# A change to a kernel

A Trainium2 kernel in raw Bass. Each change is traced through the code before it is run; then its result is given, and at the end why.

## The inputs

From the reference program:

~~~python
D_MODEL = 1024
BATCH = 1
SEQ = 512
DEPTH = 4
DEC_BATCH = 8
DEC_SEQ = 1
PAST_LEN = 256
PAGE_SIZE = 128
N_MIXERS = 3
POOL_WINDOWS = (2, 4, 8, 16)
N_POOL_GROUPS = len(POOL_WINDOWS)
POOL_GROUP = D_MODEL // N_POOL_GROUPS
POOL_HIST = max(POOL_WINDOWS) - 1
CONV_WIDTH = 31
CONV_HIST = CONV_WIDTH - 1
N_HEADS = 8
HEAD_DIM = D_MODEL // N_HEADS
QK_DIM = HEAD_DIM // 2
D_FF = -(-8 * D_MODEL // (3 * 256)) * 256
QBLOCK = 128
NORM_EPS = 1e-6
MASK_VALUE = -1e30
N_POOL_LAYERS = len(range(0, DEPTH, N_MIXERS))
N_CONV_LAYERS = len(range(1, DEPTH, N_MIXERS))
N_ATTN_LAYERS = len(range(2, DEPTH, N_MIXERS))
kernel_name = "pool_conv_diffattn_hybrid_step"
~~~

The reference program's inputs, by name, type and shape:

~~~text
x_prompt: float32 [1, 512, 1024]
x_sample: float32 [8, 1, 1024]
state_pool: float32 [2, 8, 15, 1024]
state_conv: float32 [1, 8, 30, 1024]
cache_k: float32 [1, 20, 128, 8, 2, 64]
cache_v: float32 [1, 20, 128, 8, 128]
page_table: int32 [8, 2]
norm_mix: float32 [4, 1024]
norm_ffn: float32 [4, 1024]
pool_w: float32 [2, 4, 256, 256]
pool_scale: float32 [2, 1024]
conv_w_in: float32 [1, 1024, 2048]
conv_b_in: float32 [1, 2048]
conv_dw: float32 [1, 31, 1024]
conv_dw_b: float32 [1, 1024]
conv_ln_g: float32 [1, 1024]
conv_ln_b: float32 [1, 1024]
conv_w_out: float32 [1, 1024, 1024]
conv_b_out: float32 [1, 1024]
attn_w_qkv: float32 [1, 1024, 3072]
attn_q_norm: float32 [1, 64]
attn_k_norm: float32 [1, 64]
attn_lq1: float32 [1, 64]
attn_lk1: float32 [1, 64]
attn_lq2: float32 [1, 64]
attn_lk2: float32 [1, 64]
attn_subln: float32 [1, 128]
attn_w_o: float32 [1, 1024, 1024]
ffn_w_gate: float32 [4, 1024, 2816]
ffn_w_up: float32 [4, 1024, 2816]
ffn_w_down: float32 [4, 2816, 1024]
~~~

## The kernel

This version passes the check below. Parts that the changes do not touch are left out, as marked.

~~~python
import math
from contextlib import ExitStack
import numpy as np
import concourse.bass as bass
from concourse import mybir
F32 = mybir.dt.float32
F32R = mybir.dt.float32r
I32 = mybir.dt.int32
ALU = mybir.AluOpType
ACT = mybir.ActivationFunctionType
AX = mybir.AxisListType
P = 128
D = 1024
KT = D // P
# ... lines 15 to 20 stand in the diff
PAST, PAGE = 256, 128
WINDOWS = (2, 4, 8, 16)
# ... lines 23 to 28 left out
FH = 11
PLAIN = 4
PAIRS_OF = (range(0, FH - PLAIN), range(FH - PLAIN, 2 * FH - PLAIN))
PAIRS = 2 * FH - PLAIN
LOADS, DOWN, DOWN_M = [], [], []
# ... lines 34 to 47 left out
UNIT, TILE = {}, {}
_u = _m = 0
for _name, _units, _tiles in ORDER:
    UNIT[_name], TILE[_name] = _u, _m
    _u, _m = _u + _units, _m + _tiles
UNITS = _u
V_MIX, V_FFN, V_PSCALE, V_BIN, V_DWB, V_LNG, V_LNB, V_BOUT, V_DW, V_QN, V_KN, V_SUB = (
# ... lines 55 to 62 left out
    return 32 * (b % 4) + HEADS * (b // 4) + h
KEY_BANKS = DEC * HEADS // 2
# ... lines 65 to 70 stand in the diff
    def __add__(self, k):
        return At(self.start + k, self.step, self.i)
    @property
    def v(self):
        return self.start if self.i is None else self.i * self.step + self.start
    def slot(self, depth):
        assert self.step % depth == 0
        return self.start % depth
    def turn(self, depth):
        assert self.step % depth == 0
        return At(self.start // depth, self.step // depth, self.i)
def raw_of(n):
    off = 0
    for layer in range(4):
# ... lines 85 to 92 left out
def tile_of(t, m):
    if m.i is None:
        return t[:, m.start, :]
    return t[:, bass.ds(m.v, 1), :].rearrange("p o c -> p (o c)")
# ... lines 97 to 135 left out
def trunk_step(nc, x_prompt, x_sample, state_pool, state_conv, cache_k, cache_v, page_table,
# ... lines 137 to 143 left out
    with ctx:
        place = [16512]
        def fixed(name, shape, dt=F32):
            t = nc.alloc_sbuf_tensor_at(name, shape, dt, offset=place[0])
            place[0] += (4 * int(np.prod(shape[1:])) + 31) // 32 * 32
            return t
        def overlay(start):
            at = [start]
            def take(name, shape, dt=F32):
                t = nc.alloc_sbuf_tensor_at(name, shape, dt, offset=at[0])
                at[0] += (4 * int(np.prod(shape[1:])) + 31) // 32 * 32
                take.end = at[0]
                return t
# ... lines 157 to 164 stand in the diff
        sqacc = fixed("sqacc", [P, T])
        sq = fixed("sq", [P, 2, T])
        raw = fixed("raw", [P, 4, 1024])
        w_hi = [fixed(f"w_hi{s}", [P, 1024], F32R) for s in range(2)]
        w_lo = [fixed(f"w_lo{s}", [P, 1024], F32R) for s in range(2)]
        const = fixed("const", [P, N_CONST])
        vec = fixed("vec", [P, 379])
        avg = fixed("avg", [P, P])
# ... lines 173 to 178 left out
        lam_tmp = fixed("lam_tmp", [P, QK + 4])
        stage_at = place[0]
        stage = fixed("stage", [P, D])
        temps_at = place[0]
        take = overlay(temps_at)
        g_buf = take("g_buf", [P, 2, T])
        sg_buf = take("sg_buf", [P, 2, T])
        u_buf = take("u_buf", [P, T])
# ... lines 187 to 195 stand in the diff
        xt = take("xt", [P, 3, 4, HALF])
        xt_hi = take("xt_hi", [P, 3, 4, HALF], F32R)
        block0 = take("block0", [P, 2, 512], F32R)
        xn0_lo = nc.alloc_sbuf_tensor_at("xn0_lo", [P, KT, HALF], F32R, offset=xt_at - 2 * 4 * KT * HALF)
        xt_lo = nc.alloc_sbuf_tensor_at("xt_lo", [P, 3, 4, HALF], F32R, offset=xt_at)
        arena_end = arena_at + 2 * 4 * FT * T
        assert take.end <= arena_end
        early = [nc.alloc_sbuf_tensor_at(f"early{n}", [P, 2, 512], F32R, offset=arena_at + (5 + 2 * n) * 4 * T) for n in range(2)]
        take = overlay(h_lo_at + 5 * 4 * T)
# ... lines 205 to 207 left out
        take = overlay(xin_at)
# ... lines 209 to 213 left out
        take = overlay(stage_at)
        w_sum = take("w_sum", [P, 4, 512])
        begun = [take(f"begun{n}", [P, HALF]) for n in range(3)]
        with_t1 = take("with_t1", [P, HALF])
        silu2 = take("silu2", [P, T])
        gate_n = nc.alloc_sbuf_tensor_at("gate_n", [P, T], F32, offset=stage_at + 4 * 4 * 512)
        up2, h2 = (take(n, [P, T]) for n in ("up2", "h2"))
        up_1 = up2[:, HALF:T]
        assert take.end <= arena_at
        assert arena_end <= nc.sbuf_usable_end
        assert 4 * 4 * D <= arena_at - stage_at
# ... lines 225 to 232 stand in the diff
        gain_rows = take("gain_rows", [P, D])
# ... lines 234 to 252 left out
        take = overlay(mixer_at)
# ... lines 254 to 266 left out
        take = overlay(arena_at)
# ... lines 268 to 274 left out
        act_in = g_buf
        gate_s = sg_buf
        take = overlay(temps_at)
# ... lines 278 to 280 left out
        take = overlay(mixer_at)
# ... lines 282 to 302 left out
        take = overlay(head_at)
# ... lines 304 to 308 left out
        take = overlay(temps_at)
# ... lines 310 to 316 left out
        take = overlay(xin_at)
# ... lines 318 to 321 left out
        take = overlay(arena_at)
# ... lines 323 to 330 left out
        acc = nc.alloc_psum_tensor("acc", [P, 4, 512], F32)
# ... lines 332 to 335 left out
        def sem(name):
            return ctx.enter_context(nc.semaphore(name))
        landed = [sem(f"landed{s}") for s in range(4)]
# ... lines 339 to 345 stand in the diff
        tp_full, tp_taken = sem("tp_full"), sem("tp_taken")
# ... lines 347 to 390 left out
        XS = ((xn0, xn0_hi, xn0_lo, slice(0, 4)), (xn0, xn0_hi, xn0_lo, slice(4, 8)), (xt, xt_hi, xt_lo, 1),
              (xt, xt_hi, xt_lo, 0), (xt, xt_hi, xt_lo, 2))
        XS = [(own[:, k], hi[:, k], lo[:, k]) for own, hi, lo, k in XS]
# ... lines 394 to 412 left out
        def halves(t):
            return t.rearrange("p (h c) -> p h c", h=2)
# ... lines 415 to 421 left out
        def _(sp):
            def into_raw(slot, src, cols):
                sp.dma_start(raw[:, slot, 0:cols].rearrange("p (k c) -> p k c", c=src.shape[-1]), src).then_inc(landed[slot], 16)
# ... lines 425 to 433 left out
            def load_ffn(layer):
# ... lines 435 to 438 left out
                def down_tile(half, d):
                    k0, k1 = ((0, 6), (6, FH))[d % 2]
# ... lines 441 to 469 left out
            def shifted(j):
# ... lines 471 to 474 left out
                for f in range(16 if j < 3 else BY_SP):
                    to, src = shift(j, f)
                    sp.dma_start(to, src).then_inc(glu_in[j % 2], 16)
            table = [[None, None] for b in range(DEC)]
            for i in range(KT):
                for half in range(2):
                    table[i][half] = sp.value_load(page_table[i:i + 1, half:half + 1], min_val=0, max_val=cache_k.shape[1] - 1)
                    load(At(UNIT["conv_in"] + 2 * i + half), tiles(conv_w_in[0], 0, KT, slice(half * D + i * P, half * D + (i + 1) * P)))
                if i == 0:
                    sp.wait_ge(units_done, UNIT["conv_in"])
# ... lines 485 to 493 left out
                load(At(UNIT["conv_out"] + i), tiles(conv_w_out[0], 0, KT, slice(i * P, (i + 1) * P)))
# ... lines 495 to 497 left out
            def page(dst, cache, b, landed_sem):
                for j in range(2):
                    sp.dma_start(dst[:, j, :], cache[0, bass.ds(table[b][j], 1)].rearrange("o p h d -> p (o h d)")).then_inc(landed_sem, 16)
            ck = cache_k.rearrange("l n p h c d -> l n p h (c d)")
            for h in range(HEADS):
                for j in range(3):
                    load(At(UNIT["qkv"] + 3 * h + j), tiles(attn_w_qkv[0], 0, KT, slice(j * D + h * P, j * D + (h + 1) * P)))
                if h == 0:
                    sp.wait_ge(units_done, UNIT["qkv"])
# ... lines 507 to 510 left out
                load(At(UNIT["w_o"] + i), tiles(attn_w_o[0], 0, KT, slice(i * P, (i + 1) * P)))
            sp.wait_ge(units_done, UNIT["w_o"])
# ... lines 513 to 515 left out
            sp.wait_ge(split_lo, UNIT["w_o"] + 2)
# ... lines 517 to 529 left out
                load(At(UNIT["w_o"] + i), tiles(attn_w_o[0], 0, KT, slice(i * P, (i + 1) * P)))
# ... lines 531 to 536 left out
            tb = TP["end"] + 2 * (KT - 1)
# ... lines 538 to 542 left out
            sp.wait_ge(last_stored, 32)
            sp.wait_ge(moved, 48)
# ... lines 545 to 569 stand in the diff
                pe.wait_ge(rstd_ready, r)
                for h in range(2):
                    last = pe.matmul(pair[:, h, 0:HALF], avg[:], sqacc[:, h * HALF:(h + 1) * HALF], start=True, stop=True)
                last.then_inc(mean_ready, 1)
            def first_unit(n, m, r, xi):
                def before(k):
# ... lines 576 to 582 stand in the diff
                if b >= 2:
                    pe.wait_ge(tp_taken, b - 1)
                to = bank[b % 2]
                for cols, src in parts:
                    rows_n, cols_n = src.shape[0], src.shape[-1]
                    last = pe.transpose(to[0:cols_n, cols:cols + rows_n], src, ident[0:rows_n, 0:rows_n])
# ... lines 589 to 602 left out
            def pool(q):
# ... lines 604 to 622 left out
                def group(g):
# ... lines 624 to 626 left out
                    for mt in range(2):
                        m = At(m0 + 2 * g + mt)
                        if m.start >= 2:
                            pe.wait_ge(evacuated, m.start - 1)
                        elif q == 0:
# ... lines 632 to 638 stand in the diff
                    pe.wait_ge(bands_in, 32)
                    pe.wait_ge(evacuated, m0 - 1)
# ... lines 641 to 643 left out
                    turn_tile(2, TILE["ffn2"], KT - 1)
# ... lines 645 to 704 left out
                last.then_inc(tp_full, 1)
            def ffn(layer):
# ... lines 707 to 713 stand in the diff
                    hi, lo = block_w(J - PAIRS * layer, b)
                    _, x_hi, x_lo = XS[b]
                    for k in range(4):
                        cols = slice(k * P, (k + 1) * P)
                        for t, (w, v) in enumerate(((hi, x_hi), (hi, x_lo), (lo, x_hi))):
# ... lines 719 to 721 left out
                def seven_blocks(j, tiles_done):
                    J = PAIRS * layer + j
                    if j >= 2:
                        pe.wait_ge(h_ready, FT * layer + PLAIN + j - 1)
# ... lines 726 to 731 left out
                    pe.wait_ge(evacuated, tiles_done)
# ... lines 733 to 742 left out
                def down(half, i):
                    for c in range(4):
                        d, m = at(u + DOWN[half] + 2 * c, 8, i), at(m0 + DOWN_M[half] + c, 4, i)
# ... lines 746 to 752 stand in the diff
                    for j in PAIRS_OF[half]:
                        seven_blocks(j, m0 + DOWN_M[half])
# ... lines 755 to 762 left out
            def turn_tile(layer, m0, m):
                pe.wait_ge(evacuated, m0 + DOWN_M[1] + m + 1)
# ... lines 765 to 771 left out
            def stacked(j, to):
# ... lines 773 to 776 left out
                for r in range(ROUNDS):
                    rows = P if r < ROUNDS - 1 else 32 * (SHIFTS - 1)
                    for c in range(4):
                        last = pe.matmul(to[32 * c:32 * c + 32, :], diag_z[j % 3][0:rows, r, c, :],
                                         glu_z[j % 2][0:rows, c, SHIFTS * r:SHIFTS * r + SEQ], start=r == 0, stop=r == ROUNDS - 1)
                last.then_inc(tile_stacked, 1)
            def conv_mixer():
                u, m0 = UNIT["conv_in"], TILE["conv_in"]
                for i in range(KT):
                    for half in range(2):
                        n = 2 * i + half
# ... lines 788 to 794 stand in the diff
                        if n == 14:
# ... lines 796 to 842 left out
                pe.wait_ge(evacuated, m0)
                assert u % 2 == 0 and m0 % 2 == 0
                for k in range(KT + 2):
                    for i, t in ((0, k), (1, k - 2)):
                        if 0 <= t < KT:
                            if i == 0:
# ... lines 849 to 866 stand in the diff
                def stats(i):
# ... lines 868 to 925 left out
                def turn_keys(n0, n1):
                    for n in range(n0, n1):
                        b, p = divmod(n, 4)
                        if n == 0:
                            pe.wait_ge(evacuated, TILE["w_o"])
# ... lines 931 to 960 left out
                def step_of(h, j, mid, end):
# ... lines 962 to 964 left out
                    elif h < HEADS:
# ... lines 966 to 972 stand in the diff
                def if_head(g, do, *piece):
                    if 0 <= g < HEADS:
                        do(g, *piece)
                for h in range(HEADS + 2):
# ... lines 977 to 983 left out
                    def end():
# ... lines 985 to 996 left out
                    def end():
# ... lines 998 to 1010 left out
                    def end():
# ... lines 1012 to 1052 left out
                def half_unit(i, h):
                    n, m = At(UNIT["w_o"] + i), At(TILE["w_o"] + i)
                    for k in range(KT):
                        if (i, h, k) == (1, 0, 4):
                            pe.wait_ge(os_scaled, 1)
# ... lines 1058 to 1064 stand in the diff
                for i in range(2):
                    half_unit(i, 0)
                pe.wait_ge(mix_lo_ok, MIX["attn"] + 1 + HEADS)
# ... lines 1068 to 1074 stand in the diff
            batch(0, [(k * DEC, xs_rows[:, k * P:(k + 1) * P]) for k in range(KT)])
# ... lines 1076 to 1078 left out
            for k in range(4):
                start_tile(1 + k, k, acc[:, k, :], 0)
# ... lines 1081 to 1089 left out
        def _(act):
# ... lines 1091 to 1095 left out
            def split(n, cols=1024):
                q = raw_of(n)
                act.wait_ge(landed[q.slot(4)], (q.turn(4).v + 1) * 16)
                if n.start >= 2:
                    act.wait_ge(units_done, (n + -1).v)
                act.activation(w_hi[n.slot(2)][:, 0:cols], raw[:, q.slot(4), 0:cols], ACT.Copy).then_inc(split_hi, 1)
            def squares(r, m, c):
                if r > 1 or m.start >= 2:
                    act.wait_ge(sq_added, m.v + (8 * r - 9))
                act.activation(sq[:, c % 2, :], tile_of(x, m), ACT.Square).then_inc(sq_ready, 1)
            def updated(r, tile0, m, c, gain):
                act.wait_ge(evacuated, (m + (tile0 + 1)).v)
                squares(r, m, c)
                if gain is not None:
                    g = vec[:, gain + m.start:gain + m.start + 1] if m.i is None else vec[:, bass.ds((m + gain).v, 1)]
                    act.activation(tile_of(xin_hi, m), tile_of(x, m), ACT.Copy, scale=g).then_inc(xin_hi_ok, 1)
            def token_scale(r):
                act.wait_ge(mean_ready, r)
                step(act.activation(halves(lnb[:]), pair[:, :, 0:HALF], ACT.Ln, bias=eps[:]))
                act.activation(rstd[:], lnb[:], ACT.Exp, scale=-0.5).then_inc(rstd_ready, 1)
            def take_batch(b, dst, src):
                act.wait_ge(tp_full, b + 1)
                act.activation(dst, src, ACT.Copy).then_inc(tp_taken, 1)
            def pool(q):
# ... lines 1120 to 1130 left out
                def high_next(m):
                    act.wait_ge(evacuated, TILE[f"pool{q}"] + m + 1)
                    g = V_FFN + 24 * q + m
                    act.activation(xin_hi[:, m, :], x[:, m, :], ACT.Copy, scale=vec[:, g:g + 1]).then_inc(xin_hi_ok, 1)
# ... lines 1135 to 1171 left out
                act.activation(mix_hi[:, :, SEQ:T], smp_diff[:], ACT.Copy).then_inc(mix_hi_ok, 1)
# ... lines 1173 to 1200 left out
            def ffn(layer):
# ... lines 1202 to 1210 left out
                def x_high(b):
# ... lines 1212 to 1214 left out
                    own, hi, _ = XS[b]
                    act.activation(hi, own, ACT.Copy).then_inc(xs_hi_ok, 1)
                def high(j, b):
                    q, J = raw_of_pair(layer, j), PAIRS * layer + j
                    if b < 2:
                        act.wait_ge(landed[q.slot(4)], (q.turn(4).v + 1) * 16)
                    elif b == 6:
                        act.wait_ge(landed[(q + 1).slot(4)], ((q + 1).turn(4).v + 1) * 16)
# ... lines 1223 to 1225 left out
                def h_high(f):
                    act.wait_ge(h_ready, FT * layer + f + 1)
                    act.activation(h_hi[:, f % FH, :], h2[:], ACT.Copy).then_inc(h_hi_ok, 1)
# ... lines 1229 to 1350 left out
            def conv_mixer():
# ... lines 1352 to 1395 left out
                for f in range(BY_SP, 16):
                    to, src = shift(3, f)
# ... lines 1398 to 1409 left out
                for k in range(KT):
# ... lines 1411 to 1414 left out
                    act.activation(mix_hi[:, k, :], conv[:, k, :], ACT.Copy).then_inc(mix_hi_ok, 1)
# ... lines 1416 to 1418 left out
            def attention():
                u, m0 = UNIT["qkv"], TILE["qkv"]
                token_scale(4)
                def norm(i, dst):
                    act.wait_ge(nrm_ready, i + 1)
                    act.activation(halves(dst[:]), pair[:, :, 0:HALF], ACT.Ln, bias=eps[:]).then_inc(nrm_ln, 1)
                    act.wait_ge(nrm_ln, i + 1)
                    act.activation(dst[:], dst[:], ACT.Exp, scale=-0.5).then_inc(nrm_exp, 1)
                def square(i, src, m):
                    act.wait_ge(evacuated, m + 1)
# ... lines 1429 to 1451 left out
                def take_head(h):
# ... lines 1453 to 1455 left out
                    act.activation(mix_hi[:, h, 0:SEQ], acc[:, TURN_BANK[h], :], ACT.Copy, scale=sub_gain[:]).then_inc(mix_hi_ok, 1)
                for h in range(HEADS + 2):
# ... lines 1458 to 1461 left out
                    if 1 <= h <= HEADS:
# ... lines 1463 to 1465 left out
                        for j, to in enumerate((k_tok, v_tok)):
                            act.activation(to[:, g % 2], pair[:, j, :].rearrange("p (b c) -> p b c", b=4), ACT.Copy).then_inc(t_taken, 1)
# ... lines 1468 to 1558 left out
        def _(dve):
# ... lines 1560 to 1564 left out
            def split(n, cols=1024):
                dve.wait_ge(split_hi, (n + 1).v)
                if n.start >= 2:
                    dve.wait_ge(units_done, (n + -1).v)
                dve.tensor_tensor(w_lo[n.slot(2)][:, 0:cols], raw[:, raw_of(n).slot(4), 0:cols],
# ... lines 1570 to 1576 stand in the diff
                dve.scalar_tensor_tensor(tile_of(xin_lo, m), tile_of(x, m), g, tile_of(xin_hi, m).bitcast(F32),
                                         ALU.mult, ALU.subtract).then_inc(xin_lo_ok, 1)
            def pool(q):
                u, m0, mix = UNIT[f"pool{q}"], TILE[f"pool{q}"], MIX[f"pool{q}"]
                gain = V_MIX + 24 * q
                band = POOL_IN[q][3]
                def low(m):
                    dve.wait_ge(mix_hi_ok, mix + m + 1 + (m > 1))
                    dve.scalar_tensor_tensor(mix_lo[:, m, 0:SEQ], pair[:, m % 2, :], vec[:, gain + m:gain + m + 1],
                                             mix_hi[:, m, 0:SEQ].bitcast(F32), ALU.mult, ALU.subtract).then_inc(mix_lo_ok, 1)
                def update(m):
                    if m % 4 == 3:
                        dve.wait_ge(units_done, u + m // 4 + 1)
                    else:
                        dve.wait_ge(tile_done, 6 * q + 3 * (m // 4) + m % 4 + 1)
# ... lines 1592 to 1598 stand in the diff
                def state_rows(q):
                    dve.wait_ge(gains_in[q], 32)
                    x_tok, xs_tok, _, _, out = POOL_IN[q]
                    for here, rows, col in ((slice(96, P), x_tok[96:P, 3, :], 3), (slice(0, DEC), xs_tok[:], 4)):
# ... lines 1603 to 1608 left out
                if q == 0:
                    for b in range(2, 4):
                        dve.wait_ge(rows_in[b], 16)
                        dve.tensor_tensor_reduce(out=ss_junk[:, b, :], in0=x_rows[:, b, :], in1=x_rows[:, b, :], scale=1.0, scalar=0.0,
                                                 op0=ALU.mult, op1=ALU.add, accum_out=tok[:, SS + b:SS + b + 1]).then_inc(ss_ready, 1)
# ... lines 1614 to 1623 left out
                if q:
                    dve.wait_ge(tp_taken, TP["end"])
# ... lines 1626 to 1684 left out
            def ffn(layer):
# ... lines 1686 to 1697 left out
                def x_low(b):
# ... lines 1699 to 1701 left out
                    own, hi, lo = XS[b]
                    dve.tensor_tensor(lo, own, hi.bitcast(F32), ALU.subtract).then_inc(xs_lo_ok, 1)
                def w_sum_2(j):
                    q, J = raw_of_pair(layer, j), PAIRS * layer + j
                    gate, up = (raw[:, (q + g).slot(4), :] for g in range(2))
                    for g in range(2):
                        dve.wait_ge(landed[(q + g).slot(4)], ((q + g).turn(4).v + 1) * 16)
                    if J:
                        dve.wait_ge(blk_lo, 7 * J - 2)
                    dve.tensor_tensor(w_sum[:, 0, :], up[:, 0:512], up[:, 512:1024], ALU.add).then_inc(w_summed, 1)
# ... lines 1712 to 1714 left out
                def w_sum_4(j):
# ... lines 1716 to 1719 left out
                    dve.tensor_tensor(w_sum[:, 3, :], raw[:, q.slot(4), 512:1024], w_sum[:, 1, :], ALU.subtract).then_inc(w_summed, 1)
                def low(j, b):
                    dve.wait_ge(blk_hi, 7 * (PAIRS * layer + j) + b + 1)
                    hi, lo = block_w(j, b)
                    dve.tensor_tensor(lo, block_of(b, raw_of_pair(layer, j)), hi.bitcast(F32), ALU.subtract).then_inc(blk_lo, 1)
                def h_low(f):
                    dve.wait_ge(h_hi_ok, FT * layer + f + 1)
                    dve.tensor_tensor(h_lo[:, f % FH, :], h2[:], h_hi[:, f % FH, :].bitcast(F32), ALU.subtract).then_inc(h_lo_ok, 1)
                for c in range(PLAIN):
                    n, f = At(u + 2 * c), FT * layer + c
                    if c + 1 == PLAIN:
                        w_sum_2(0)
                        w_sum_4(0)
# ... lines 1733 to 1739 stand in the diff
                        for b in range(4):
                            low(0, b)
# ... lines 1742 to 1744 left out
                    if c + 2 == PLAIN:
                        x_low(1)
                        x_low(2)
                    if c == 1:
                        dve.wait_ge(x_scaled, layer + 1)
                        dve.wait_ge(stored, 16 * STORED[("pool0", "conv", "attn", "pool1")[layer]])
                        for to, a, b, made in ((xt[:, 0], xn1[:, 0:4], xn0[:, 0:4], 0), (xt[:, 1], xn1[:, 4:8], xt[:, 0], 1),
                                         (xt3[:], xn0[:, 4:8], xt[:, 1], 2), (xt[:, 2], xn1[:, 4:8], xn1[:, 0:4], 0)):
                            if made:
# ... lines 1754 to 1760 stand in the diff
                        for b in (5, 6):
                            x_low(b)
                            low(0, b)
                    dve.wait_ge(sg_ready, f + 1)
                    dve.wait_ge(evacuated, m0 + 2 * c + 2)
                    dve.tensor_tensor(h2[:], up2[:], silu2[:], ALU.mult).then_inc(h_ready, 1)
                    if c + 1 < PLAIN:
# ... lines 1768 to 1779 left out
                def join(j, ahead, last):
                    J, f = PAIRS * layer + j, PLAIN + j
                    gate_0, only_t1, gate_1 = (block_bank(J, b) for b in (1, 3, 5))
                    for b in range(7):
                        dve.wait_ge(blk_done, 7 * J + b + 1)
                        if b == 1:
                            dve.wait_ge(begun_ok, 3 * J + 1)
                            dve.wait_ge(h_ready, FT * layer + f)
                            dve.tensor_tensor(silu2[:, 0:HALF], gate_0, begun[0][:], ALU.add).then_inc(joined, 1)
                        if b == 3:
                            dve.wait_ge(begun_ok, 3 * J + 2)
                            dve.tensor_tensor(with_t1[:], only_t1, begun[1][:], ALU.add).then_inc(joined, 1)
                        if b == 4:
                            dve.wait_ge(begun_ok, 3 * J + 3)
                            dve.tensor_tensor(up_1, only_t1, begun[2][:], ALU.add).then_inc(joined, 1)
                        if b == 5:
                            dve.wait_ge(joined, 4 * J + 2)
                            dve.tensor_tensor(silu2[:, HALF:T], gate_1, with_t1[:], ALU.add).then_inc(joined, 1)
                        if b == 6:
# ... lines 1799 to 1801 left out
                            dve.tensor_tensor(h2[:, 0:HALF], block_bank(J, 6), silu2[:, 0:HALF], ALU.mult).then_inc(h_ready, 1)
# ... lines 1803 to 1812 left out
                def down_first():
                    for c in range(KT):
# ... lines 1815 to 1818 left out
                        else:
                            w_sum_2(j)
                            w_sum_4(j)
# ... lines 1822 to 1828 stand in the diff
                            for b in (5, 6):
                                low(j, b)
                            w_sum_2(j + 1)
                def down(i):
                    for c in range(4):
                        n, m = at(u + DOWN[1] + 2 * c, 8, i), at(c, 4, i)
                        last = i != 0 and c == 3 if layer >= 2 else False
# ... lines 1836 to 1843 stand in the diff
                                dve.wait_ge(sq_ready, 48)
                                dve.wait_ge(sq_added, 47)
                                dve.tensor_tensor(sqacc[:], sqacc[:], sq[:, 1, :], ALU.add).then_inc(sq_added, 1)
# ... lines 1847 to 1868 left out
            def conv_mixer():
# ... lines 1870 to 1879 left out
                def taps(f0, f1):
                    for f in range(f0, f1):
# ... lines 1882 to 1888 left out
                        else:
                            ins = dve.scalar_tensor_tensor(out, glu[:, i, w:w + SEQ], tap, tap_sum, ALU.mult, ALU.add)
# ... lines 1891 to 1894 left out
                for i in range(KT):
                    n = At(u + 2 * i)
# ... lines 1897 to 1908 stand in the diff
                    dve.scalar_tensor_tensor(glu[:, i, HIST_C:HIST_C + T], act_in[:, 0, :], vec[:, V_BIN + i:V_BIN + i + 1],
                                             gate_s[:, i % 2, :], ALU.add, ALU.mult).then_inc(glu_ready, 1)
# ... lines 1911 to 1916 left out
                dve.tensor_tensor(sq[:, 1, 0:SEQ], conv[:, 0, 0:SEQ], conv[:, 1, 0:SEQ], ALU.add).then_inc(conv_summed, 1)
                dve.wait_ge(conv_summed, 1)
                dve.tensor_tensor(sq[:, 1, 0:SEQ], sq[:, 1, 0:SEQ], conv[:, 3, 0:SEQ], ALU.add).then_inc(conv_summed, 1)
# ... lines 1920 to 1925 left out
                dve.tensor_tensor(conv[:, k, SEQ:T], conv[:, k, SEQ:T], sample_bias(k), ALU.add).then_inc(conv_s_ready, 1)
# ... lines 1927 to 1929 left out
                dve.tensor_tensor(conv[:, k, SEQ:T], conv[:, k, SEQ:T], sample_bias(k), ALU.add).then_inc(conv_s_ready, 1)
                dve.wait_ge(conv_s_ready, 2)
                dve.tensor_tensor(sq[:, 1, SEQ:T], conv[:, 0, SEQ:T], conv[:, 1, SEQ:T], ALU.add).then_inc(conv_summed, 1)
                dve.wait_ge(conv_summed, 3)
                dve.tensor_tensor(sq[:, 1, SEQ:T], sq[:, 1, SEQ:T], conv[:, 3, SEQ:T], ALU.add).then_inc(conv_summed, 1)
                dve.wait_ge(cmean, 1)
                for k in range(KT):
                    dve.tensor_tensor(halves(conv[:, k, :]), halves(conv[:, k, :]), acc[:, 0:2, 0:HALF], ALU.subtract).then_inc(cent, 1)
                dve.wait_ge(crstd, 1)
                for j in range(KT + 2):
                    if j < KT:
                        dve.tensor_tensor(glu[:, j, 0:T], conv[:, j, :], sq[:, 0, :], ALU.mult).then_inc(cnorm, 1)
                    if j >= 2:
                        k = j - 2
                        dve.wait_ge(mix_hi_ok, MIX["conv"] + k + 1)
                        dve.tensor_tensor(mix_lo[:, k, :], conv[:, k, :], mix_hi[:, k, :].bitcast(F32), ALU.subtract).then_inc(mix_lo_ok, 1)
# ... lines 1946 to 1953 stand in the diff
                u, m0 = UNIT["qkv"], TILE["qkv"]
                dve.wait_ge(rstd_ready, 5)
                def project(h, j, dst):
                    n = At(u + 3 * h + j)
                    dve.wait_ge(units_done, (n + 1).v)
                    if h:
                        if j < 2:
                            dve.wait_ge(qkn_ready, 2 * h)
# ... lines 1962 to 1968 stand in the diff
                    dve.wait_ge(bias_ready, g + 1)
# ... lines 1970 to 2122 left out
                for t in range(2):
                    here = slice(SEQ + 4 * t, SEQ + 4 * t + 4)
                    ins = dve.scalar_tensor_tensor(mix_lo[:, :, here],
                                                   bank7[:, 0:R].rearrange("p (g u h) -> p u h g", g=4, u=4)[:, t], sub_gain[:],
                                                   mix_hi[:, :, here].bitcast(F32), ALU.mult, ALU.subtract)
                ins.then_inc(mix_lo_ok, 1)
# ... lines 2129 to 2135 stand in the diff
            ffn(0)
            conv_mixer()
            ffn(1)
            attention()
            ffn(2)
            pool(1)
            ffn(3)
        @block.gpsimd
        def _(pool_e):
            def add_squares(r):
                for m in range(KT - (r == 6)):
# ... lines 2147 to 2151 left out
                    else:
                        pool_e.wait_ge(sq_added, 8 * r + m - 8)
                        pool_e.tensor_tensor(sqacc[:], sqacc[:], sq[:, m % 2, :], ALU.add).then_inc(sq_added, 1)
# ... lines 2155 to 2159 left out
            def state_rows(q):
                out = POOL_IN[q][4]
                if q:
                    pool_e.wait_ge(units_done, UNIT["pool1"])
# ... lines 2164 to 2197 left out
            for q in range(2):
# ... lines 2199 to 2211 left out
                for t, i in enumerate(POOL_TILES):
                    out = conv[:, i, 0:SEQ]
                    for w in range(1, TAPS):
# ... lines 2215 to 2225 left out
                        pool_e.tensor_tensor(out, out, prod_p[:, p % 3, :], ALU.add).then_inc(prod_added, 1)
# ... lines 2227 to 2237 left out
                def save(dst, h, src):
                    to = dst[:].rearrange("p (g u h) -> p h u g", g=4, u=4)
                    pool_e.tensor_copy(to[:, h, 0:2, :], src[:, SEQ:T].rearrange("p (u g) -> p u g", u=2)).then_inc(saved_s, 1)
# ... lines 2241 to 2243 left out
                pool_e.wait_ge(units_done, UNIT["qkv"])
                for h in range(HEADS + 1):
                    if h < HEADS:
                        if h >= 2:
                            pool_e.wait_ge(s_taken, 3 * (h - 1))
                        pool_e.tensor_scalar(bias_h[:, h % 2, :], const[:, C_DIST:C_DIST + SEQ], 2.0 ** -(h + 1) / SCALE, 0.0,
                                             ALU.mult, ALU.add).then_inc(bias_ready, 1)
                        pool_e.wait_ge(evacuated, TILE["qkv"] + 3 * h + 3)
# ... lines 2252 to 2315 left out
~~~

## The check

Each version is built for the chip and then run in the instruction-level simulator with its race detector on. The run must end, and the outputs must be finite and agree with the reference within bounds. A version can fail by a data race, a semaphore race, a deadlock, NaN or inf, wrong values, a read of memory that it has not written, or a refusal by the build. The simulator fills memory that was never written with NaN and refuses most reads of bytes that still belong to an earlier tile.

## Change 1, to the kernel above

~~~diff
--- before.py
+++ after.py
@@ -15,6 +15,9 @@
 SEQ, DEC = 512, 8
 T = SEQ + DEC
 HALF = T // 2
+BANK = 512
+FIRST = 282
+REST = T - FIRST
 FF = 2816
 FT = FF // P
 HEADS, QK = 8, 64
@@ -65,6 +68,10 @@
 TURN_BANK = (0, 1, 2, 0, 1, 2, 3, 1)
 def key_takes(n):
     return n // 3 + 1 if n % 3 == 2 else 2 * (n // 3) + n % 3 + 1
+ONE_PIECE = {TILE[f"ffn{layer}"] + j for layer in range(4) for j in range(2 * PLAIN)}
+ONE_PIECE |= {TILE["conv_in"] + j for j in range(2 * KT)} | {TILE["qkv"] + j for j in range(3 * HEADS)} | {TILE["conv_out"]}
+def folds_to(m):
+    return sum(1 for t in range(m + 1) if t not in ONE_PIECE)
 class At:
     def __init__(self, start, step=0, i=None):
         self.start, self.step, self.i = start, step, i
@@ -157,8 +164,8 @@
             return take
         x = fixed("x", [P, KT, T])
         xin_at = place[0]
-        xin_hi = fixed("xin_hi", [P, KT, T], F32R)
-        xin_lo = fixed("xin_lo", [P, KT, T], F32R)
+        xin = fixed("xin", [P, 2, KT, T], F32R)
+        xin_hi, xin_lo = xin[:, 0], xin[:, 1]
         rstd_at = place[0]
         rstd = fixed("rstd", [P, T])
         lnb = fixed("lnb", [P, T])
@@ -187,9 +194,9 @@
         h_buf = take("h_buf", [P, 2, T])
         arena_at = take.end
         take = overlay(arena_at)
-        h_hi = take("h_hi", [P, FH, T], F32R)
-        h_lo_at = take.end
-        h_lo = take("h_lo", [P, FH, T], F32R)
+        h_lo_at = arena_at + 4 * FH * T
+        h_both = take("h_both", [P, 2, FH, T], F32R)
+        h_hi, h_lo = h_both[:, 0], h_both[:, 1]
         xn0 = take("xn0", [P, KT, HALF])
         xn0_hi = take("xn0_hi", [P, KT, HALF], F32R)
         xt_at = take.end
@@ -225,8 +232,8 @@
         ident = const[:, C_ID:C_ID + P]
         blk = const[:, C_BLK:C_BLK + P]
         take = overlay(arena_at)
-        mix_hi = take("mix_hi", [P, KT, T], F32R)
-        mix_lo = take("mix_lo", [P, KT, T], F32R)
+        mix_both = take("mix_both", [P, 2, KT, T], F32R)
+        mix_hi, mix_lo = mix_both[:, 0], mix_both[:, 1]
         mixer_at = take.end
         take = overlay(mixer_at)
         band_s = take("band_s", [P, 4, 4, BAND])
@@ -339,7 +346,7 @@
         split_hi, split_lo = sem("split_hi"), sem("split_lo")
         units_done = sem("units_done")
         tile_done = sem("tile_done")
-        evacuated = sem("evacuated")
+        evacuated, folded = sem("evacuated"), sem("folded")
         sq_ready, sq_added = sem("sq_ready"), sem("sq_added")
         mean_ready, rstd_ready = sem("mean_ready"), sem("rstd_ready")
         xin_hi_ok, xin_lo_ok = sem("xin_hi_ok"), sem("xin_lo_ok")
@@ -545,25 +552,37 @@
             sp.wait_ge(stored, 16 * STORED["end"])
         @block.tensor
         def _(pe):
-            def half_products(m, h, w_tile, s, k_hi, k_lo, start, stop):
-                b = 2 * m.slot(2) + h
-                for t, (w, v) in enumerate(((w_hi[s], k_hi), (w_hi[s], k_lo), (w_lo[s], k_hi))):
-                    last = pe.matmul(acc[:, b, 0:HALF], w[:, w_tile * P:(w_tile + 1) * P],
-                                     v[:, h * HALF:(h + 1) * HALF],
-                                     start=start and t == 0, stop=stop and t == 2)
-                return last
-            def tile_products(m, w_tile, s, k_hi, k_lo, start, stop):
-                for h in range(2):
-                    last = half_products(m, h, w_tile, s, k_hi, k_lo, start, stop)
-                return last
-            def unit(n, m, hi, lo, k0=0, k1=KT, kn_=KT, before=None):
+            PARTS = (slice(0, FIRST), slice(FIRST, T))
+            def part_of(h):
+                return acc[:, 0, BANK - FIRST:BANK] if h == 0 else acc[:, 1, 0:REST]
+            def first_part(m, w_tile, s, both, start, stop):
+                to = acc[:, 2 * m.slot(2), BANK - FIRST:BANK]
+                w = slice(w_tile * P, (w_tile + 1) * P)
+                pe.matmul(to, w_hi[s][:, w], both[:, 0, 0:FIRST], start=start, stop=False)
+                pe.matmul(to, w_hi[s][:, w], both[:, 1, 0:FIRST], start=False, stop=False)
+                return pe.matmul(to, w_lo[s][:, w], both[:, 0, 0:FIRST], start=False, stop=stop)
+            def second_part(m, w_tile, s, both, start, stop):
+                to = acc[:, 2 * m.slot(2) + 1, 0:2 * REST]
+                w = slice(w_tile * P, (w_tile + 1) * P)
+                pe.matmul(to.rearrange("p (x c) -> p x c", x=2), w_hi[s][:, w], both[:, :, FIRST:T], start=start, stop=False)
+                return pe.matmul(to[:, 0:REST], w_lo[s][:, w], both[:, 0, FIRST:T], start=False, stop=stop)
+            def second_part_apart(m, w_tile, s, both, start, stop):
+                to = acc[:, 2 * m.slot(2) + 1, 0:REST]
+                w = slice(w_tile * P, (w_tile + 1) * P)
+                pe.matmul(to, w_hi[s][:, w], both[:, 0, FIRST:T], start=start, stop=False)
+                pe.matmul(to, w_hi[s][:, w], both[:, 1, FIRST:T], start=False, stop=False)
+                return pe.matmul(to, w_lo[s][:, w], both[:, 0, FIRST:T], start=False, stop=stop)
+            def tile_products(m, w_tile, s, both, start, stop, second=second_part):
+                first_part(m, w_tile, s, both, start, stop)
+                return second(m, w_tile, s, both, start, stop)
+            def unit(n, m, both, k0=0, k1=KT, kn_=KT, before=None, second=second_part):
                 pe.wait_ge(split_lo, (n + 1).v)
                 if k0 == 0 and (m.i is not None or m.start >= 2):
                     pe.wait_ge(evacuated, (m + -1).v)
                 for k in range(k0, k1):
                     if before is not None:
                         before(k)
-                    last = tile_products(m, k - k0, n.slot(2), hi[:, k, :], lo[:, k, :], k == 0, k == kn_ - 1)
+                    last = tile_products(m, k - k0, n.slot(2), both[:, :, k, :], k == 0, k == kn_ - 1, second)
                 last.then_inc(units_done, 1)
             def means(r):
                 pe.wait_ge(sq_added, 8 * r)
@@ -576,7 +595,7 @@
                     pe.wait_ge(xin_lo_ok, 8 * xi + k + 1)
                     if k == 5 and r not in (1, 7):
                         means(r)
-                unit(n, m, xin_hi, xin_lo, before=before)
+                unit(n, m, xin, before=before, second=second_part_apart)
                 if r in (1, 7):
                     means(r)
             def batch(b, parts, dst=None):
@@ -632,7 +651,7 @@
                             pe.wait_ge(tp_taken, 3 + 2 * mt)
                         for k in range(2):
                             last = tile_products(m, ((g % 2) * 2 + k) * 2 + mt, n.slot(2),
-                                                 mix_hi[:, 2 * g + k, :], mix_lo[:, 2 * g + k, :], k == 0, k == 1)
+                                                 mix_both[:, :, 2 * g + k, :], k == 0, k == 1)
                         last.then_inc(units_done if (g % 2, mt) == (1, 1) else tile_done, 1)
                 if q:
                     pe.wait_ge(hist_in, 64)
@@ -707,7 +726,7 @@
                 u, m0, r = UNIT[f"ffn{layer}"], TILE[f"ffn{layer}"], 2 * layer + 1
                 first_unit(At(u), At(m0), r, XIN[r])
                 for j in range(1, 2 * PLAIN):
-                    unit(At(u + j), At(m0 + j), xin_hi, xin_lo)
+                    unit(At(u + j), At(m0 + j), xin, second=second_part_apart)
                 def block(J, b):
                     pe.wait_ge(blk_lo, 7 * J + b + 1)
                     pe.wait_ge(xs_lo_ok, 7 * layer + b + 1)
@@ -746,7 +765,7 @@
                         for j, (k0, k1) in enumerate(((0, 6), (6, FH))):
                             def before(k):
                                 pe.wait_ge(h_lo_ok, FT * layer + FH * half + k + 1)
-                            unit(d + j, m, h_hi, h_lo, k0, k1, FH, before if c == 0 else None)
+                            unit(d + j, m, h_both, k0, k1, FH, before if c == 0 else None)
                             if half and layer >= 2 and j == 0 and i + c:
                                 turn_tile(layer, m0, 4 * i + c - 1)
                 for half in range(2):
@@ -788,7 +807,7 @@
                         if n == 0:
                             first_unit(At(u), At(m0), 2, XIN[2])
                         else:
-                            unit(At(u + n), At(m0 + n), xin_hi, xin_lo)
+                            unit(At(u + n), At(m0 + n), xin, second=second_part_apart)
                         if n == 12:
                             pe.wait_ge(tp_taken, TP["conv"] + 4)
                             stacked(0, bank6)
@@ -849,18 +868,18 @@
                                 pe.wait_ge(mix_hi_ok, MIX["conv"] + t + 1)
                                 for w in (w_hi, w_lo):
                                     for h in range(2):
-                                        pe.matmul(acc[:, h, 0:HALF], w[0][:, t * P:(t + 1) * P], mix_hi[:, t, h * HALF:(h + 1) * HALF],
+                                        pe.matmul(part_of(h), w[0][:, t * P:(t + 1) * P], mix_hi[:, t, PARTS[h]],
                                                   start=t == 0 and w is w_hi, stop=False)
                                 pe.wait_ge(mix_lo_ok, MIX["conv"] + t + 1)
                                 for h in range(2):
-                                    last = pe.matmul(acc[:, h, 0:HALF], w_hi[0][:, t * P:(t + 1) * P],
-                                                     mix_lo[:, t, h * HALF:(h + 1) * HALF], start=False, stop=t == KT - 1)
+                                    last = pe.matmul(part_of(h), w_hi[0][:, t * P:(t + 1) * P],
+                                                     mix_lo[:, t, PARTS[h]], start=False, stop=t == KT - 1)
                             else:
-                                last = tile_products(At(m0 + i), t, At(u + i).slot(2), mix_hi[:, t, :], mix_lo[:, t, :], t == 0, t == KT - 1)
+                                last = tile_products(At(m0 + i), t, At(u + i).slot(2), mix_both[:, :, t, :], t == 0, t == KT - 1)
                             if t == KT - 1:
                                 last.then_inc(units_done, 1)
                 for i in range(2, KT):
-                    unit(At(u + i), At(m0 + i), mix_hi, mix_lo)
+                    unit(At(u + i), At(m0 + i), mix_both)
             def attention():
                 u, m0 = UNIT["qkv"], TILE["qkv"]
                 pe.wait_ge(consts_in, 16)
@@ -966,7 +985,7 @@
                         def before(k):
                             if k == KT // 2:
                                 mid()
-                        unit(n, m, xin_hi, xin_lo, before=before)
+                        unit(n, m, xin, before=before, second=second_part_apart)
                     else:
                         mid()
                     end()
@@ -1058,7 +1077,7 @@
                             pe.transpose(bank7[:, 0:R], os_tok[:], ident).then_inc(os_back, 1)
                         if (i, h) == (0, 0) and k >= 6:
                             pe.wait_ge(mix_lo_ok, MIX["attn"] + k + 1)
-                        last = half_products(m, h, k, n.slot(2), mix_hi[:, k, :], mix_lo[:, k, :], k == 0, k == KT - 1)
+                        last = (first_part, second_part)[h](m, k, n.slot(2), mix_both[:, :, k, :], k == 0, k == KT - 1)
                     return last
                 pe.wait_ge(split_lo, UNIT["w_o"] + 2)
                 pe.wait_ge(mix_lo_ok, MIX["attn"] + 6)
@@ -1068,7 +1087,7 @@
                 for i in range(2):
                     half_unit(i, 1).then_inc(units_done, 1)
                 for i in range(2, KT):
-                    unit(At(UNIT["w_o"] + i), At(TILE["w_o"] + i), mix_hi, mix_lo)
+                    unit(At(UNIT["w_o"] + i), At(TILE["w_o"] + i), mix_both)
             pe.wait_ge(ready0, 2)
             pe.wait_ge(ident_in, 16)
             pe.wait_ge(rows_in[4], 16)
@@ -1570,7 +1589,12 @@
                                   w_hi[n.slot(2)][:, 0:cols].bitcast(F32), ALU.subtract).then_inc(split_lo, 1)
             def accumulator(m):
                 b = 2 * m.slot(2)
-                return acc[:, b:b + 2, 0:HALF]
+                return acc[:, b:b + 2, :].rearrange("p b c -> p (b c)")[:, BANK - FIRST:BANK - FIRST + T]
+            def extra_of(m):
+                return acc[:, 2 * m.slot(2) + 1, REST:2 * REST]
+            def add_extra(m, to):
+                dve.tensor_tensor(to[:, FIRST:T], extra_of(m), to[:, FIRST:T], ALU.add).then_inc(folded, 1)
+                dve.wait_ge(folded, At(folds_to(m.start), m.step, m.i).v)
             def next_low(xi, m, gain):
                 dve.wait_ge(xin_hi_ok, m.v + (8 * xi + 1))
                 g = vec[:, gain + m.start:gain + m.start + 1] if m.i is None else vec[:, bass.ds((m + gain).v, 1)]
@@ -1592,7 +1616,10 @@
                     if q == 0:
                         dve.wait_ge(tp_taken, m + 2 + (m > 3))
                     s = V_PSCALE + 8 * q + m
-                    dve.scalar_tensor_tensor(halves(x[:, m, :]), accumulator(At(m0 + m)), vec[:, s:s + 1], halves(x[:, m, :]),
+                    dve.scalar_tensor_tensor(x[:, m, FIRST:T], extra_of(At(m0 + m)), vec[:, s:s + 1], x[:, m, FIRST:T],
+                                             ALU.mult, ALU.add).then_inc(folded, 1)
+                    dve.wait_ge(folded, folds_to(m0 + m))
+                    dve.scalar_tensor_tensor(x[:, m, :], accumulator(At(m0 + m)), vec[:, s:s + 1], x[:, m, :],
                                              ALU.mult, ALU.add).then_inc(evacuated, 1)
                     if m == 3:
                         split(At(u + 2))
@@ -1733,7 +1760,7 @@
                     dve.wait_ge(units_done, n.start + 1)
                     if c:
                         dve.wait_ge(sg_ready, f)
-                    dve.tensor_tensor(halves(gate_n[:]), accumulator(At(0)), halves(rstd[:]), ALU.mult).then_inc(evacuated, 1)
+                    dve.tensor_tensor(gate_n[:], accumulator(At(0)), rstd[:], ALU.mult).then_inc(evacuated, 1)
                     if c + 1 < PLAIN:
                         split(n + 2)
                     else:
@@ -1754,7 +1781,7 @@
                                 dve.wait_ge(x_summed, 4 * layer + made)
                             dve.tensor_tensor(to, a, b, ALU.subtract).then_inc(x_summed, 1)
                     dve.wait_ge(units_done, n.start + 2)
-                    dve.tensor_tensor(halves(up2[:]), accumulator(At(1)), halves(rstd[:]), ALU.mult).then_inc(evacuated, 1)
+                    dve.tensor_tensor(up2[:], accumulator(At(1)), rstd[:], ALU.mult).then_inc(evacuated, 1)
                     if c + 1 == PLAIN:
                         low(0, 4)
                         x_low(4)
@@ -1822,7 +1849,8 @@
                             for b in range(5):
                                 low(j, b)
                         dve.wait_ge(units_done, n.start + 2)
-                        dve.tensor_tensor(halves(x[:, c, :]), accumulator(At(c)), halves(x[:, c, :]), ALU.add).then_inc(evacuated, 1)
+                        add_extra(At(m0 + DOWN_M[0] + c), x[:, c, :])
+                        dve.tensor_tensor(x[:, c, :], accumulator(At(c)), x[:, c, :], ALU.add).then_inc(evacuated, 1)
                         if c + 1 < KT:
                             split(n + 3, 640)
                         else:
@@ -1836,8 +1864,9 @@
                         if n.i is not None or n.start + 2 < UNITS:
                             split(n + 2, 1024 if layer < 2 and c == 3 or last else 768)
                         dve.wait_ge(units_done, (n + 2).v)
+                        add_extra(m + (m0 + DOWN_M[1]), tile_of(x, m))
                         out = tile_of(x, m) if layer < 3 else x_out[:, c, :]
-                        dve.tensor_tensor(halves(out), accumulator(At(c)), halves(tile_of(x, m)), ALU.add)\
+                        dve.tensor_tensor(out, accumulator(At(c)), tile_of(x, m), ALU.add)\
                            .then_inc(evacuated, 1)
                         if n.i is not None or n.start + 3 < UNITS:
                             if layer == 2 and n.i is None and m.start == KT - 1:
@@ -1897,12 +1926,12 @@
                     dve.wait_ge(units_done, (n + 1).v)
                     if i:
                         dve.wait_ge(glu_ready, i)
-                    dve.tensor_tensor(halves(act_in[:, 0, :]), accumulator(At(0)), halves(rstd[:]), ALU.mult).then_inc(evacuated, 1)
+                    dve.tensor_tensor(act_in[:, 0, :], accumulator(At(0)), rstd[:], ALU.mult).then_inc(evacuated, 1)
                     split(n + 2)
                     if i >= 2:
                         taps(TAPS_IN_LOOP[i - 1], (TAPS_IN_LOOP[i - 1] + TAPS_IN_LOOP[i]) // 2)
                     dve.wait_ge(units_done, (n + 2).v)
-                    dve.tensor_tensor(halves(act_in[:, 1, :]), accumulator(At(1)), halves(rstd[:]), ALU.mult).then_inc(evacuated, 1)
+                    dve.tensor_tensor(act_in[:, 1, :], accumulator(At(1)), rstd[:], ALU.mult).then_inc(evacuated, 1)
                     split(n + 3)
                     dve.wait_ge(gate_ready, i + 1)
                     dve.wait_ge(evacuated, m0 + 2 * i + 1)
@@ -1946,8 +1975,10 @@
                 u = UNIT["conv_out"]
                 for i in range(KT):
                     dve.wait_ge(units_done, u + i + 1)
-                    dve.scalar_tensor_tensor(halves(x[:, i, :]), accumulator(At(i)), vec[:, V_BOUT + i:V_BOUT + i + 1],
-                                             halves(x[:, i, :]), ALU.add, ALU.add).then_inc(evacuated, 1)
+                    if i:
+                        add_extra(At(TILE["conv_out"] + i), x[:, i, :])
+                    dve.scalar_tensor_tensor(x[:, i, :], accumulator(At(i)), vec[:, V_BOUT + i:V_BOUT + i + 1],
+                                             x[:, i, :], ALU.add, ALU.add).then_inc(evacuated, 1)
                     split(At(u + i + 2))
                     next_low(XIN[3], At(i), V_FFN + 8)
             def attention():
@@ -1962,7 +1993,7 @@
                         else:
                             dve.wait_ge(t_ready, h)
                             dve.wait_ge(saved_s, 4 * h)
-                    dve.tensor_tensor(halves(dst[:]), accumulator(At(m0 + 3 * h + j)), halves(rstd[:]), ALU.mult).then_inc(evacuated, 1)
+                    dve.tensor_tensor(dst[:], accumulator(At(m0 + 3 * h + j)), rstd[:], ALU.mult).then_inc(evacuated, 1)
                     split(n + 2)
                 def maxima(g, piece):
                     dve.wait_ge(qk_ready, 3 * g + piece + 1)
@@ -2129,7 +2160,8 @@
                 u = UNIT["w_o"]
                 for i in range(KT):
                     dve.wait_ge(units_done, u + i + 1)
-                    dve.tensor_tensor(halves(x[:, i, :]), accumulator(At(i)), halves(x[:, i, :]), ALU.add).then_inc(evacuated, 1)
+                    add_extra(At(TILE["w_o"] + i), x[:, i, :])
+                    dve.tensor_tensor(x[:, i, :], accumulator(At(i)), x[:, i, :], ALU.add).then_inc(evacuated, 1)
                     split(At(u + i + 2))
                     next_low(XIN[5], At(i), V_FFN + 16)
             pool(0)
~~~

### Trace

1. Hunks in order.
 - Constants: BANK=512, FIRST=282, REST=520-282=238.
 - `ONE_PIECE` and `folds_to` count the tiles that get a fold.
 - `xin`, `h_both` and `mix_both` join each hi/lo pair in one tensor.
 - Semaphore `folded` is new.
 - PE: `first_part`, `second_part` and `second_part_apart` replace the half products; callers pass pairs. `part_of` serves conv_out tile 0, and `half_unit` picks a part by `h`.
 - DVE: `accumulator` becomes one 520-column run over two banks; `extra_of` and `add_extra` are new. Pool, ffn down, conv_out and w_o fold; ffn plain tiles, conv_in and qkv only drop `halves`.

2. Layout in SBUF. One xin half is 4*8*520 = 16640 bytes = 32*520, so no padding stood between the old tensors. One h half is 4*11*520 = 22880 = 32*715, and `h_lo_at = arena_at + 4 * FH * T` is the old start. mix has the same size as xin. All later offsets, `early` and `xn0` included, stay put. The views are `xin[:, 0]` and the like, shaped [P, KT, T] ([P, FH, T] for h), so `xin_hi[:, m, :]` names the same bytes as before, and the same instructions still write them. Growth is zero.

3. Columns in PSUM. Slot 0: `acc[:, 0, 230:512]` is 282 columns and `acc[:, 1, 0:476]` is 2*238. Slot 1 takes banks 2 and 3. The flattened accumulator runs from 230 to 750, which is bank b columns 230..511 (x columns 0..281), then bank b+1 columns 0..237 (x columns 282..519). The two runs meet exactly. `extra_of` is columns 238..475. Each matmul stays in one bank and within 512 columns: 282, 476 and 238.

4. Does the wide product lose a sum? At k=0 `second_part` issues hi weights on `both[:, :, FIRST:T]`, start=True, writing 476 columns: hi values in 0..237, lo values in 238..475. Then `w_lo` on the hi values goes to 0..237 with start=False and adds. At k=1 the wide product has start=False and adds to both runs; at the last k the same. The Trainium skill's PSUM page says a first matmul clears the bits of the whole bank over the written quadrants. The first part lies in the other bank, so neither start clears the other's bits. The total is hi*hi + lo*hi in 0..237 and hi*lo in 238..475: all three old terms, once the extra is added.

5. Is a column left open because only 0..237 receives stop=True? The same PSUM page says the last flag has no observable effect and that the bits stay set. The bank's final matmul carries stop. The extras are complete before `units_done`, since that increment sits on a later matmul of the same queue and the TensorE page says matmuls complete in program order.

6. Operand shapes. `both[:, :, FIRST:T]` is [P, 2, 238], and the output rearranges to [P, 2, 238]. The middle step is 4160 elements for mix and 5720 for h, staying on the same partition. Both steps fit the signed 16-bit field that the SBUF page describes. Dtype is F32R on both operands as before. `add_extra` has one PSUM and one SBUF input, which the PSUM page allows on VectorE.

7. Which tiles fold, and do producer and consumer agree?
 - `second_part_apart`: `first_unit`, ffn j=1..7, conv_in n=1..15, qkv. conv_out tile 0 uses `part_of`, three separate products. That is exactly `ONE_PIECE`: 8 per ffn, 16, 24 and 1.
 - `second_part`: pool groups, both down halves, conv_out tiles 1..7, w_o tiles 0..7. DVE folds all of these; conv_out has `if i:`.
 No tile is folded without extras, and none with extras goes unfolded.

8. Values of `folded`. pool0 tile m waits folds_to(m)=m+1: 1..8. The table that sets `TILE` is left out, but the waits show its use: `turn_tile` waits `m0 + DOWN_M[1] + m + 1` on evacuated, so tiles count evacuations. Eight plain tiles then give eight plus eight down tiles in ffn0. Down half 0 tile c waits 9+c; half 1 waits 17+4i+c. For a runtime i, `At(folds_to(m.start), m.step, m.i).v` is the folds up to the start plus 4*i; tiles in that run are all counted, so the linear form holds at the first and last trip. conv_out tile 1 adds the next one, tile 0 having none. Every increment is on DVE and the wait follows it directly, so no different increment can meet it.

9. Same-engine read after write. The fold writes `x[:, m, 282:520]`; the next instruction reads and rewrites `x[:, m, :]`. The VectorE page warns that its drain does not make this safe. `dve.wait_ge(folded, ...)` stands between, in `add_extra` and in the pool copy alike. That closes it.

10. Can PE refill a bank while extras are still read? `unit` waits `evacuated` at m-1, which covers tile m-2. That increment comes from the second DVE instruction, issued only after `folded` proves the extra read complete. The bank rule therefore holds.

11. Layer 3, half 1: previously only `x_out` was written; now x itself gains a fold. The fold comes after the half-0 write of that x tile and before the sum into `x_out`. Printed readers of `turn_tile` and `evacuated` follow the second instruction. A reader of x there in a left-out line is not visible; half 0 already rewrote the same tile.

12. Moved boundary at 282. In w_o, `half_unit(i, 0)` reads prompt columns 0..281, below SEQ=512, so sample columns 512..519 still belong to h=1. Before h=1 stands `pe.wait_ge(mix_lo_ok, MIX["attn"] + 1 + HEADS)`, covering the sample low part. In h=0 the `k >= 6` wait covers whole prompt rows of mix_lo.

13. conv_out's skewed loop: tile 1 at k uses t=k-2, and tile 0 has already waited hi and lo for that t; at k=9, t=7 was waited at k=7. Tile 0 is in banks 0 and 1, tile 1 in 2 and 3, by the assertion that m0 is even. Mean subtraction reads `acc[:, 0:2, 0:HALF]`, but the mix_hi wait for t=0 lies downstream of it through `cnorm`, so overwriting is ordered. pool0's waits at tp_taken 3 and 5 cover whole banks 0, 1 and then 2, 3, so columns beyond 260 add no new conflict.

14. Weighing: no fault follows from the printed lines. The riskiest new access is the fold's read of columns 238..475 with the in-place rewrite of x, closed by `dve.wait_ge(folded, ...)` before the evacuation. Some doubt remains over left-out readers of acc and builder treatment of indexed views. The forecast is a pass.

Verdict before the run: it passes the check (chance of passing: 84 in 100).

### Result

The version passed the check. It also gave the right result on a Trainium2 chip.

## Why change 1 passed

A near version deadlocked:

~~~text
DeadlockException: Deadlock detected!
simulate(): machine quiescent with 42 timeline(s) still parked — deadlock:
  core 0 I-18173: parked on SemWait { wait: SyncWait { sync_type: semaphore, id: 106, ant_name: Some("units_done"), wait_mode: sem_ge_imm, wait_value: Some(14), wait_reg: None }, receive_overhead_ns: 8 }
  core 0 I-22688: parked on SemWait { wait: SyncWait { sync_type: semaphore, id: 109, ant_name: Some("folded"), wait_mode: sem_ge_imm, wait_value: Some(17), wait_reg: None }, receive_overhead_ns: 7 }
[cut]
~~~

From that version to this one:

~~~diff
--- before.py
+++ after.py
@@ -69,4 +69,8 @@
 def key_takes(n):
     return n // 3 + 1 if n % 3 == 2 else 2 * (n // 3) + n % 3 + 1
+ONE_PIECE = {TILE[f"ffn{layer}"] + j for layer in range(4) for j in range(2 * PLAIN)}
+ONE_PIECE |= {TILE["conv_in"] + j for j in range(2 * KT)} | {TILE["qkv"] + j for j in range(3 * HEADS)} | {TILE["conv_out"]}
+def folds_to(m):
+    return sum(1 for t in range(m + 1) if t not in ONE_PIECE)
 class At:
     def __init__(self, start, step=0, i=None):
@@ -1591,5 +1595,5 @@
             def add_extra(m, to):
                 dve.tensor_tensor(to[:, FIRST:T], extra_of(m), to[:, FIRST:T], ALU.add).then_inc(folded, 1)
-                dve.wait_ge(folded, (m + 1).v)
+                dve.wait_ge(folded, At(folds_to(m.start), m.step, m.i).v)
             def next_low(xi, m, gain):
                 dve.wait_ge(xin_hi_ok, m.v + (8 * xi + 1))
@@ -1615,5 +1619,5 @@
                     dve.scalar_tensor_tensor(x[:, m, FIRST:T], extra_of(At(m0 + m)), vec[:, s:s + 1], x[:, m, FIRST:T],
                                              ALU.mult, ALU.add).then_inc(folded, 1)
-                    dve.wait_ge(folded, m0 + m + 1)
+                    dve.wait_ge(folded, folds_to(m0 + m))
                     dve.scalar_tensor_tensor(x[:, m, :], accumulator(At(m0 + m)), vec[:, s:s + 1], x[:, m, :],
                                              ALU.mult, ALU.add).then_inc(evacuated, 1)
@@ -1972,5 +1976,6 @@
                 for i in range(KT):
                     dve.wait_ge(units_done, u + i + 1)
-                    add_extra(At(TILE["conv_out"] + i), x[:, i, :])
+                    if i:
+                        add_extra(At(TILE["conv_out"] + i), x[:, i, :])
                     dve.scalar_tensor_tensor(x[:, i, :], accumulator(At(i)), vec[:, V_BOUT + i:V_BOUT + i + 1],
                                              x[:, i, :], ALU.add, ALU.add).then_inc(evacuated, 1)
~~~

The riskiest place is the new counter. `folded` rises once per folded tile, while tile indices also count tiles whose three products stay apart and are never folded. `dve.wait_ge(folded, At(folds_to(m.start), m.step, m.i).v)` keeps the two apart by counting only tiles outside `ONE_PIECE`.

The near version waited for the tile index plus one: `(m + 1).v` in `add_extra` and `m0 + m + 1` in the pool. In pool0 that agrees, since tiles 0 to 7 all fold and the waits are 1 to 8. ffn0 then has 8 plain tiles, 8 to 15, without a fold. Its first down tile is 16: the fold raises `folded` from 8 to 9, and the old wait asks for 17. The message shows a wait on `folded` with value 17, likely this one; `folds_to(16)` is 9. Only DVE raises `folded`, and DVE is the engine that waits, so nothing can meet it. The `units_done` wait at 14 is likely an engine held up behind DVE, whose later `split` calls never run. The pool wait `m0 + m + 1` has the same fault at pool1 (not run). The `if i:` mends a separate fault that the run did not reach: conv_out tile 0 would have folded columns that none of its own products wrote.

The deciding rule, that a wait on a semaphore which only the waiting engine raises must not exceed the increments issued before it, comes from the code; the message confirms the number.

The trace in hindsight. The forecast was right. Step 8 decided it: pool0 waits 1 to 8, half 0 waits 9+c, half 1 waits 17+4i+c, which match one increment per folded tile. Step 7 supports it by matching `ONE_PIECE` with the tiles that use `second_part_apart` or `part_of`. 

Step 8 inferred the tile table, which is left out; the 17 in the message fits that inference. Step 11 left unseen readers of x in layer 3 open, and step 13 leaned on unprinted ACT lines for `cnorm` and for what the `tp_taken` waits cover. The pass settles those doubts for the simulator, including the indexed views doubted in step 14. The chip run gave the right result.

To carry over. When a new semaphore is raised for only some tiles but its waits are computed from the tile index, count the increments issued before each wait, above all at the first tile after a run that raises none.
